# A change to a kernel

A Trainium2 kernel in Tile. Each change is traced through the code before it is run; then its result is given, and at the end why.

## The inputs

From the reference program:

~~~python
D_MODEL = 1024
BATCH = 1
SEQ = 1024
DEPTH = 1
DEC_BATCH = 8
DEC_SEQ = 4
PAST_LEN = 8192
PAGE_SIZE = 128
GM_WIDTH = D_MODEL
GM_GROUPS = 8
GM_GROUP_DIM = GM_WIDTH // GM_GROUPS
GM_CHUNK = 128
DN_HEADS = 8
DN_HEAD_DIM = D_MODEL // DN_HEADS
DN_WIDTH = DN_HEADS * DN_HEAD_DIM
DN_CONV = 4
DN_CHUNK = 64
D_FF = 2816
IN_COLS = 2 * GM_WIDTH + 4 * DN_WIDTH + 2 * DN_HEADS + 2 * D_MODEL
ALPHA = (2.0 * DEPTH) ** 0.25
BETA_INIT = (8.0 * DEPTH) ** -0.25
LN_EPS = 1e-5
RMS_EPS = 1e-6
kernel_name = 'hybrid_gmlp_gdn_macaron_deepnorm_step'
_first_inputs = setup_inputs
_narrow_inputs = setup_inputs
~~~

The reference program's inputs, by name, type and shape:

~~~text
x_prompt: float32 [1, 1024, 1024]
x_sample: float32 [8, 4, 1024]
state_conv: float32 [1, 8, 3, 3072]
state_ssm: float32 [1, 8, 8, 128, 128]
ffn1_w_up: float32 [1, 1024, 5632]
ffn1_w_down: float32 [1, 2816, 1024]
ln1_g: float32 [1, 1024]
ln1_b: float32 [1, 1024]
w_in: float32 [1, 1024, 8208]
b_in: float32 [1, 8208]
gm_v_g: float32 [1, 1024]
gm_v_b: float32 [1, 1024]
gm_w_s: float32 [1, 8, 128, 128]
gm_b_s: float32 [1, 8, 128]
dn_conv_w: float32 [1, 4, 3072]
dn_a_log: float32 [1, 8]
dn_dt_bias: float32 [1, 8]
dn_norm_w: float32 [1, 128]
w_branch_a: float32 [1, 1024, 1024]
w_branch_b: float32 [1, 1024, 1024]
w_out: float32 [1, 1024, 1024]
ln2_g: float32 [1, 1024]
ln2_b: float32 [1, 1024]
ffn2_w_up: float32 [1, 1024, 5632]
ffn2_w_down: float32 [1, 2816, 1024]
ln3_g: float32 [1, 1024]
ln3_b: float32 [1, 1024]
~~~

## The kernel

This version passes the check below. Parts that the changes do not touch are left out, as marked.

~~~python
import math
from collections import deque
from contextlib import ExitStack
import numpy as np
import concourse.bacc as bacc
import concourse.bass as bass
import concourse.tile as tile
from concourse import mybir
from concourse.bass_utils import run_bass_kernel_spmd
F32 = mybir.dt.float32
F32R = mybir.dt.float32r
I32 = mybir.dt.int32
AF = mybir.ActivationFunctionType
ALU = mybir.AluOpType
AX = mybir.AxisListType
PSUM = bass.MemoryType.PSUM
DRAM = bass.MemoryType.DRAM
P = 128
NT = 1056
NP = 1024
C = 352
NC = 3
KT = 8
NFF = 22
# ... lines 25 to 33 stand in the diff
PLN = 0
PB = 48
PCW = PB + 64
# ... lines 37 to 51 left out
    same = s // 4 == t // 4
# ... lines 53 to 63 left out
def pack(inp):
# ... lines 65 to 91 left out
    sc = a["state_conv"][0]
    sc = np.concatenate([sc[:, :, 1024:2048], sc[:, :, :1024], sc[:, :, 2048:]], 2)
# ... lines 94 to 100 left out
def unpack(r):
# ... lines 102 to 106 left out
    sp = np.asarray(r["sp"]).transpose(1, 0, 2).reshape(1, 1, 8, P, P)
# ... lines 108 to 114 left out
        self.end = 0.0
# ... lines 116 to 137 left out
class Act:
# ... lines 139 to 148 left out
    def hi(self, k, c, n=1):
        return self.tile("h", c)[:, k * C:(k + n) * C]
    def lo(self, k, c, n=1):
        return self.tile("l", c)[:, k * C:(k + n) * C]
class Stream:
# ... lines 154 to 164 left out
    def split_to(self, n):
        k, nc = self.k, self.k.nc
        while self.ns < min(n, len(self.specs)):
            i = self.ns
            self.load_to(i + 1)
            k.cur = k.pet
            _, w, sc = self.specs[i]
            raw = self.raw.pop(i)
            hi = k.row(f"wh{i}", F32R, w)
            lo = k.row(f"wl{i}", F32R, w)
            if sc == 1.0:
                nc.scalar.copy(hi, raw)
                k.tt(lo, raw, hi.bitcast(F32), ALU.subtract, 2.0)
            else:
                nc.scalar.activation(hi, raw, AF.Copy, scale=sc)
                nc.vector.scalar_tensor_tensor(out=lo, in0=raw, scalar=sc, in1=hi.bitcast(F32), op0=ALU.mult, op1=ALU.subtract)
            self.parts[i] = (hi, lo)
            self.ns += 1
    def get(self, i):
        self.split_to(i + 1)
        return self.parts[i]
class Kern:
    def __init__(self, nc, tc, I, O, scratch=None):
        self.cur = 0.0
        self.nc, self.tc, self.I, self.O = Core(self, nc), tc, I, O
        self.dbg = scratch or {}
        self.pend = []
        self.lanes = {}
# ... lines 193 to 198 stand in the diff
        return self.rows.tile([P, w], dt, name=f"{name}_{self.n}", tag="row")
    def small(self, name, w=C, dt=F32):
        self.n += 1
        return self.smalls.tile([P, w], dt, name=f"{name}_{self.n}", tag="sm")
    def tiny(self, name, w):
        self.n += 1
        return self.tinies.tile([P, w], F32, name=f"{name}_{self.n}", tag="ty")
    def big(self, name, w=4 * NT):
        self.n += 1
        return self.bigs.tile([P, w], F32, name=f"{name}_{self.n}", tag="big")
    def ps(self, name="ps"):
        self.n += 1
        return self.psum.tile([P, 512], F32, name=f"{name}_{self.n}", tag="ps")
# ... lines 212 to 214 left out
        return self.dram.tile(list(shape), F32, name="scr_" + name)
    def const(self, name, shape, dt=F32):
        return self.consts.tile(list(shape), dt, name=name)
    def tt(self, out, in0, in1, op, slack=0.4):
        v, g = self.nc.vector, self.nc.gpsimd
        n = 1
        for d in out.shape[1:]:
            n *= d
        tv, tg = max(v.end, self.cur) + 0.1 + n * 1.04e-3, max(g.end, self.cur) + 0.12 + n * 2.2e-3
        (g if tg < tv + slack else v).tensor_tensor(out=out, in0=in0, in1=in1, op=op)
    def flush(self):
        p, self.pend = self.pend, []
        for f in p:
            self.cur = self.pet
            f()
    def add_bg(self, g, lane=None, delay=0.0):
        if lane is None:
            self.n += 1
            lane = f"lane{self.n}"
        self.lanes.setdefault(lane, deque()).append([g, self.pet + delay])
        return g
    def later(self, delay, f):
        def g():
            f()
            return
            yield
        self.add_bg(g(), None, delay)
    def step(self, lane):
        q = self.lanes[lane]
        e = q[0]
        if e[1] > self.pet:
            return
        self.cur = self.pet
        try:
            d = next(e[0])
            e[1] = max(self.cur, self.pet) + (0.3 if d is None else d)
        except StopIteration:
            q.popleft()
            if q:
                q[0][1] = max(q[0][1], self.pet)
            else:
                del self.lanes[lane]
    def tick(self):
        for lane in list(self.lanes):
# ... lines 259 to 269 stand in the diff
            self.tick()
    def piece(self, mm, evac):
        mm()
        self.flush()
        if evac is not None:
            self.pend.append(evac)
    def pe(self, n, t):
        self.pet += n * t
        self.cur = max(self.cur, self.pet)
    def mm3(self, ps, ui_lhs, rhs, ks, m=P):
# ... lines 280 to 291 left out
    def unit_piece(self, ui, X, c, evac, m=P):
        hi, lo = self.st.get(ui)
        w = hi.shape[1] // KT
        ps = self.ps()
# ... lines 296 to 320 left out
    def ln_gen(self, c, which, emit):
# ... lines 322 to 327 left out
        sq = []
# ... lines 329 to 355 left out
        for i, (o, n) in enumerate(((0, 128), (128, 128), (256, 96))):
# ... lines 357 to 359 left out
        for h in range(2):
            a = self.acc4(h, c)
            v.tensor_tensor(out=a, in0=a, in1=rs[:, :C].unsqueeze(1).to_broadcast([P, 4, C]), op=ALU.mult)
            for s in range(2):
                for f in range(4 * h, 4 * h + 4):
# ... lines 365 to 370 stand in the diff
    DOWNS = [(2 * g, 2 * g + 1) for g in range(9)] + [(18,), (19, 20, 21)]
    def ffn_specs(self, i):
        out = []
        def up(j):
            for kind, o in (("a", 0), ("g", NFF)):
                out.append((self.I[f"wu{i}"][o + j].rearrange("p k c -> p (k c)"), 1024, 1.0, (kind, j)))
        for g, js in enumerate(self.DOWNS):
            for j in js:
# ... lines 379 to 383 left out
    def ffn(self, base, X, wait, last):
        nc = self.nc
        specs = self.specs
        at = {}
# ... lines 388 to 393 left out
        def up(j, c):
            if j not in H:
                H[j] = (self.row(f"hh{j}", F32R), self.row(f"hl{j}", F32R))
            hold = {}
            def ev_a(ps):
                hold["a"] = ps
            def ev_g(pg):
                pa = hold["a"]
# ... lines 402 to 423 left out
        for g, js in enumerate(self.DOWNS):
# ... lines 425 to 457 left out
        for c in range(NC):
            for f in range(KT):
# ... lines 460 to 462 left out
            self.pend.append(lambda c=c: last(c))
        return at["d", 21] + 1
    def mix_specs(self):
        I = self.I
# ... lines 467 to 474 stand in the diff
                out.append((I[kind][j].rearrange("p k c -> p (k c)"), 1024, 1.0, (n, j)))
        for c in range(NC):
            for j in range(8):
                out.append((I["wo"][j].rearrange("p k c -> p (k c)"), 1024, 0.5, ("o", c * 8 + j)))
        return out
    def block(self, keys, X, evac, major=False, wait=None, done=None, start=None):
        st, at = self.st, self.at
        if major:
            st.split_to(at[keys[0]] + 2)
            for c in range(NC):
                if wait:
                    wait(c)
                for i, key in enumerate(keys):
                    if c == 0:
                        st.split_to(at[key] + 2)
                        st.load_to(at[key] + 4)
                        if start:
                            start(key)
                    self.unit_piece(at[key], X, c, lambda ps, key=key, c=c: evac(key, c, ps), 16 if key[0] == "bd" else P)
                if done:
                    self.pend.append(lambda c=c: done(c))
        else:
            for key in keys:
                st.split_to(at[key] + 1)
                st.load_to(at[key] + 3)
                if start:
                    start(key)
                for c in range(NC):
                    self.unit_piece(at[key], X, c, lambda ps, key=key, c=c: evac(key, c, ps))
                    if c == 0:
                        st.split_to(at[key] + 2)
                        st.load_to(at[key] + 4)
    def bias(self, u):
        return self.prm[:, PB + u:PB + u + 1]
    def bd_gen(self, bdf):
        nc, con = self.nc, self.const
# ... lines 511 to 521 left out
        def t3(name):
# ... lines 523 to 526 left out
        xx = t3("xx")
# ... lines 528 to 531 left out
        nc.scalar.activation(ex, ab, AF.Exp, scale=-1.0)
# ... lines 533 to 581 left out
        pt = self.ps("gt")
# ... lines 583 to 585 left out
        gr = self.small("gr", 160)
        v.tensor_copy(gr[0:64, 0:P], pt[0:64, 0:P])
# ... lines 588 to 594 stand in the diff
        pc = self.row(f"pc{un}", F32, NP)
        self.n += 1
        sx = self.tinies.tile([P, 56], F32, name=f"sx{un}_{self.n}", tag="sx", bufs=6).rearrange("p (b x) -> p b x", x=7)
# ... lines 598 to 601 left out
    def conv_evac(self, pc, un, c, ps):
        a, b = self.nc.scalar.activation, self.bias(un)
# ... lines 604 to 625 left out
        nc.scalar.activation(th, acc, AF.Tanh, scale=0.5)
        yield
        nc.vector.scalar_tensor_tensor(out=acc, in0=th, scalar=1.0, in1=acc, op0=ALU.add, op1=ALU.mult)
    def tr8(self, src):
        nc = self.nc
        pa, pb = self.ps("ta"), self.ps("tb")
# ... lines 632 to 635 left out
    def mm8(self, lhs, rhs):
        nc = self.nc
        pa, pb = self.ps("ma"), self.ps("mb")
        for n in range(8):
            nc.tensor.matmul((pa, pb)[n // 4][:, (n % 4) * P:(n % 4 + 1) * P], lhs[:, n * P:(n + 1) * P], rhs[:, n * P:(n + 1) * P],
                             start=True, stop=True)
        self.pe(8, 0.218)
        return pa, pb
    def halves(self, x):
        return x[:, 0:512], x[:, 512:1024]
    def v3(self, x):
        return x.rearrange("p (n j) -> p n j", j=P)
    def bc(self, col, n0=0, n=8):
        return col[:, n0:n0 + n].unsqueeze(2).to_broadcast([P, n, P])
# ... lines 650 to 653 left out
    def k_gen(self, h, pc):
# ... lines 655 to 659 left out
        A = [hb[:, i * 1024:(i + 1) * 1024] for i in range(4)]
# ... lines 661 to 671 left out
        pa, pb = self.tr8(acc)
# ... lines 673 to 676 left out
        kt = A[1]
# ... lines 678 to 681 left out
        pa, pb = self.mm8(acc, acc)
        sp, rk = self.tiny("sp", 8), self.tiny("rk", 8)
# ... lines 684 to 692 left out
        kp = A[3]
# ... lines 694 to 698 left out
    def q_gen(self, h, pc):
# ... lines 700 to 703 left out
        k, gb, e2 = self.row("kr", F32, 1024), self.row("gb", F32, 1024), self.row("e2", F32, 1024)
# ... lines 705 to 708 left out
        pa, pb = self.tr8(acc)
# ... lines 710 to 715 left out
        pa, pb = self.mm8(k, acc)
# ... lines 717 to 737 left out
    def v_gen(self, h, pc):
        nc = self.nc
        acc = self.row(f"v{h}")
        yield from self.conv(pc, 16 + h, acc)
        yield
        pa, pb = self.tr8(acc)
        nc.sync.dma_start(self.scks[:, h, 64:96], acc[:, 1024:1056])
        yield
        vt = self.row("vt", F32, 1024)
        for i, x in enumerate((pa, pb)):
# ... lines 748 to 753 stand in the diff
        while self.kdone < 8:
            yield 1.0
        yield 4.0
        Ab, Tb = self.big("sA", 4096), self.big("sT", 4096)
        for h in range(8):
            for s in range(2):
                p0 = h * 16 + s * 8
                nc.sync.dma_start(Ab[p0:p0 + 8, :].rearrange("n (i j) -> n i j", j=64),
                                  self.scN[h, s * 64:(s + 1) * 64, :, s * 64:(s + 1) * 64].rearrange("i n j -> n i j"))
        nc.gpsimd.memset(Tb, 0.0)
        nc.gpsimd.memset(Tb[:, 0:4096:65], 1.0)
        A, T = Ab.rearrange("p (i j) -> p i j", j=64), Tb.rearrange("p (c j) -> p c j", j=64)
        yield 8.0
        cost = 0.0
        m0, m1 = self.row("sP", F32, 1024), self.row("sQ", F32, 1024)
        def prod(e, i, c0, o, m):
            n, w = min(16, i - c0), i - c0
            x = m[:, o:o + n * w].rearrange("p (c j) -> p c j", j=w)
            e.tensor_tensor(out=x, in0=T[:, c0:c0 + n, c0:i], in1=A[:, i, c0:i].unsqueeze(1).to_broadcast([P, n, w]), op=ALU.mult)
            return c0, n, x
        def fold(i, c0, n, x):
# ... lines 775 to 782 stand in the diff
                fold(i, *b1)
            if v.end > self.pet + 1.5:
                yield -1.0
        for s in range(4):
            nc.scalar.copy(A[:, s * 16:(s + 1) * 16, :], T[:, :, s * 16:(s + 1) * 16].rearrange("p c j -> p j c"))
# ... lines 788 to 791 left out
    def comb_gen(self, h):
        nc = self.nc
        while not self.solved:
            yield 1.0
        tt = self.row(f"tt{h}", F32, 1024)
        t3 = self.v3(tt)
        b4 = self.scT.rearrange("(h s n) (j i) -> h s j n i", s=2, n=8, i=64)
        bn = self.scTn.rearrange("(h s n) (j i) -> h s j n i", s=2, n=8, i=64)
        for s in range(2):
            nc.sync.dma_start(t3[s * 64:(s + 1) * 64, :, s * 64:(s + 1) * 64], b4[h, s])
# ... lines 802 to 816 stand in the diff
        for n in range(8):
            nc.tensor.matmul(px[0:64, n * 64:(n + 1) * 64], tn[0:64, n * 64:(n + 1) * 64], xx[0:64, n * 64:(n + 1) * 64],
                             start=True, stop=True)
        self.pe(8, 0.15)
        yield
        nc.scalar.copy(t3[0:64, :, 64:128], px[0:64].rearrange("p (n j) -> p n j", j=64))
        yield
        nc.vector.tensor_tensor(out=t3, in0=t3, in1=self.bc(self.brk[:, h, :]), op=ALU.mult)
        yield
        nc.sync.dma_start(self.sctt[:, :, h, :].rearrange("n p j -> p n j"), t3)
        self.combed += 1
    def scan_load(self, c):
# ... lines 829 to 878 stand in the diff
        nc.sync.dma_start(self.v3(z), self.scz[:, :, c * P:(c + 1) * P].rearrange("h p t -> p h t"))
        po = self.ps("oa"), self.ps("ob")
        for h in range(8):
            o = po[h // 4][:, (h % 4) * P:(h % 4 + 1) * P]
            sl = slice(h * P, (h + 1) * P)
# ... lines 884 to 891 stand in the diff
        pt = self.ps("pt"), self.ps("pt")
        for h in range(8):
            nc.tensor.transpose(pt[h // 4][:, (h % 4) * P:(h % 4 + 1) * P], on[:, h * P:(h + 1) * P], self.ident)
        self.pe(8, 0.107)
        yield
        for i, x in enumerate(pt):
            zz = self.halves(z)[i]
            nc.vector.scalar_tensor_tensor(out=zz, in0=x, scalar=self.nwh, in1=zz, op0=ALU.mult, op1=ALU.mult)
        yield
        nc.sync.dma_start(self.scyb[:, :, c * P:(c + 1) * P].rearrange("h p t -> p h t"), self.v3(z))
    def o_norm(self, po, m, on, eq):
# ... lines 903 to 915 stand in the diff
            v.tensor_tensor(out=self.v3(on)[0:m, 4 * i:4 * i + 4], in0=self.v3(po[i])[0:m], in1=self.bc(y, 4 * i, 4)[0:m], op=ALU.mult)
    def sample_gen(self, i):
        nc = self.nc
# ... lines 919 to 924 stand in the diff
            nc.sync.dma_start(r.rearrange("p (b x) -> p b x", b=2), self.I["s0"][b:b + 2, :, hs, :].rearrange("b p h j -> p b (h j)"))
            S0 += [r[:, 0:512], r[:, 512:1024]]
# ... lines 927 to 932 stand in the diff
        sq = self.row("ssq", F32, 512)
        for g, (dst, off) in enumerate(((kt, 0), (None, 32), (vt, 64))):
# ... lines 935 to 939 left out
            if g < 2:
                nc.scalar.activation(sq[0:32], pt[0:32], AF.Square)
# ... lines 942 to 947 left out
        v.tensor_scalar(out=x[0:32], in0=self.ssk[0:32, hs, 8], scalar1=4e-6, scalar2=None, op0=ALU.add)
        v.reciprocal(t[0:32], x[0:32])
        br = self.brk[0:32, hs, 8]
        v.tensor_tensor(out=br, in0=self.beta[0:32, 8, hs], in1=t[0:32], op=ALU.mult)
# ... lines 952 to 954 left out
        self.tt(self.v3(vt)[0:32], self.v3(vt)[0:32], x[0:32].unsqueeze(2).to_broadcast(b4), ALU.mult)
        eqs = self.tiny("seq", 4)
# ... lines 957 to 965 stand in the diff
            return self.cst[0:32, o:o + 32].unsqueeze(1).to_broadcast(m4)
        v.tensor_tensor(out=d3[1], in0=d3[0], in1=mask(CM1S), op=ALU.add)
        v.tensor_tensor(out=d3[2], in0=d3[0], in1=mask(CM2S), op=ALU.add)
        nc.scalar.activation(d3[1], d3[1], AF.Exp)
        nc.scalar.activation(d3[2], d3[2], AF.Exp, scale=-1.0)
# ... lines 971 to 982 left out
        N, qk = d3[1], d3[2]
# ... lines 984 to 1039 left out
        W = kS[0:32, 0:512]
        nc.scalar.copy(W, pw[0:32])
        yield
        po = self.ps("so")
        for h in range(4):
            mm(po[0:32, h * P:(h + 1) * P], qk[:, h, :], W[:, h * P:(h + 1) * P], start=True, stop=False)
            mm(po[0:32, h * P:(h + 1) * P], ident[0:32, 0:32], qS[:, h * P:(h + 1) * P], start=False, stop=True)
        self.pe(8, 0.218)
# ... lines 1048 to 1053 stand in the diff
        pt = self.ps("spt")
        for h in range(4):
            tr(pt[:, h * 32:(h + 1) * 32], on[0:32, h * P:(h + 1) * P], ident[0:32, 0:32])
# ... lines 1057 to 1060 left out
        nc.sync.dma_start(self.scyb[hs, :, 1024:1056].rearrange("h p t -> p h t"), zs.rearrange("p (h t) -> p h t", t=32))
        eT = self.eTots.rearrange("p (b h) -> p b h", b=8)
        for h in range(4):
# ... lines 1064 to 1068 left out
            for b in range(8):
                mm(pu[b // 4][:, (b % 4) * P:(b % 4 + 1) * P], km[0:32, b * P:(b + 1) * P], W[:, h * P:(h + 1) * P],
# ... lines 1071 to 1073 left out
            for b in range(8):
                s = S0[b][:, h * P:(h + 1) * P]
                v.scalar_tensor_tensor(out=s, in0=s, scalar=eT[:, b, 4 * i + h:4 * i + h + 1], in1=pu[b // 4][:, (b % 4) * P:(b % 4 + 1) * P],
                                       op0=ALU.mult, op1=ALU.add)
# ... lines 1078 to 1093 stand in the diff
        yield
        for n in range(8):
            nc.scalar.copy(vtm[n][:, j * P:(j + 1) * P], (pa, pb)[n // 4][:, (n % 4) * P:(n % 4 + 1) * P])
        nc.scalar.copy(vtm[8][0:32, j * P:(j + 1) * P], ps[0:32, 0:P])
    def gvln_gen(self, vtm, hold):
        nc = self.nc
        v = nc.vector
# ... lines 1101 to 1106 stand in the diff
        m3 = mv.rearrange("p (n x) -> p n x", x=2)
        v.memset(mv, 1.0)
        for n in range(9):
            m = P if n < 8 else 32
            st = self.tiny("bst", 12)
            for i in range(2):
                v.bn_stats(out=st[0:m, i * 6:(i + 1) * 6], in_=vtm[n][0:m, i * 512:(i + 1) * 512])
            v.bn_aggr(out=m3[0:m, n, :], in_=st[0:m].rearrange("p (a b) -> p a b", a=2))
            yield -0.5
        vx, vy, vt = self.tiny("vx", 9), self.tiny("vy", 9), self.tiny("vt", 9)
# ... lines 1117 to 1141 left out
    def mix_gen(self, g, vtm, hold, out):
        nc = self.nc
        pa, pb, pc = self.ps("xa"), self.ps("xb"), self.ps("xc")
        sl = slice(g * P, (g + 1) * P)
        for n in range(8):
            nc.tensor.matmul((pa, pb)[n // 4][:, (n % 4) * P:(n % 4 + 1) * P], vtm[n][:, sl], hold["ws"][:, sl], start=True, stop=True)
        nc.tensor.matmul(pc[:, 0:32], vtm[8][0:32, sl], hold["wss"][0:32, g, :], start=True, stop=True)
        self.pe(9, 0.218)
        yield
        bs = hold["bs"][:, sl]
        for i, x in enumerate((pa, pb)):
            nc.vector.tensor_tensor(out=self.v3(out[:, i * 512:(i + 1) * 512]), in0=self.v3(x),
# ... lines 1154 to 1159 stand in the diff
        v = nc.vector
        self.at = {s[3]: i for i, s in enumerate(self.specs) if i >= base}
        d3 = lambda n, a, b, p=P: con(n, [p, a, b])
        self.beta = d3("beta", 9, 8)
# ... lines 1164 to 1170 stand in the diff
        nc.sync.dma_start(bbd, I["bbd"])
        hbias = con("hb", [P, 24])
        v.tensor_scalar(out=hbias, in0=self.prm[:, PB + UGA:PB + UGA + 24], scalar1=0.5, scalar2=None, op0=ALU.mult)
        nwh = self.nwh = con("nwh", [P, 1])
# ... lines 1175 to 1177 left out
        sc = self.scr
        self.scG, self.scGs = sc("G", (64, P)), sc("Gs", (8, 32))
        for n in ("kp", "kt", "qp", "qk", "vt", "tt"):
            setattr(self, "sc" + n, sc(n, (8, P, 8, P)))
        self.scN = sc("N", (8, P, 8, P))
# ... lines 1183 to 1185 left out
        self.scz, self.scyb = sc("z", (8, P, NT)), sc("yb", (8, P, NT))
        scg = {n: sc(n, (8, P, NT)) for n in ("ga", "gb")}
        scya = sc("ya", (NC, P, KT, C))
        bdf = self.row("bdf")
        pcs = {}
        gts, hold, gens, mx, vtm = {}, {}, {}, {}, {}
        def start(key):
            kind, h = key
            if kind in "kqv":
                pcs[key] = self.conv_start({"k": 0, "q": 8, "v": 16}[kind] + h)
        def evac(key, c, ps):
            kind, h = key
# ... lines 1198 to 1202 left out
            un = {"k": 0, "q": 8, "v": 16}[kind] + h
            self.conv_evac(pcs[key], un, c, ps)
            if c == 2:
                pc = pcs.pop(key)
                f = {"k": self.k_gen, "q": self.q_gen, "v": self.v_gen}[kind]
                gens[key] = self.add_bg(f(h, pc), f"{kind}{h % 2}", 0.8)
        kqv = [(n, h) for n in "kqv" for h in range(8)]
        self.block([("bd", 0)] + kqv[:3], X, evac, major=True, wait=wait, start=start)
# ... lines 1211 to 1313 stand in the diff
            gens["b", c] = self.add_bg(load_split(YB, lambda c, k, n: self.scyb[k:k + n, :, c * C:(c + 1) * C].rearrange("k p n -> p k n"), c))
        def wait_of(k):
            def w(c):
                self.flush()
                if (k, c) not in gens:
                    return
                self.drain(gens[k, c])
# ... lines 1321 to 1331 stand in the diff
            for f in range(8):
                self.split_x(MM, f, c, mv(f, c))
                if f % 4 == 3:
                    yield
            for i in range(2):
                nc.sync.dma_start(M[i].rearrange("p (k n) -> p k n", k=4)[:, :, c * C:(c + 1) * C], x1s[c, :, 4 * i:4 * i + 4, :])
# ... lines 1338 to 1342 left out
        self.block(pb[:3], YB, evac_p, major=True, wait=wait_of("b"), start=start_p)
# ... lines 1344 to 1347 left out
        for c in range(NC):
            self.flush()
            self.drain(gens["m", c])
# ... lines 1351 to 1359 left out
            self.pend.append(lambda c=c: last(c))
        return self.at["o", 23] + 1
    def build(self, ctx, upto="all"):
        nc, tc, I, O = self.nc, self.tc, self.I, self.O
        e = ctx.enter_context
        e(tc.manual_schedule())
        self.consts = e(tc.tile_pool(name="consts", bufs=1))
        self.rows = e(tc.tile_pool(name="rows", bufs=NROWS))
# ... lines 1368 to 1374 stand in the diff
        n1 = len(self.specs)
        self.specs += self.mix_specs()
        n2 = len(self.specs)
# ... lines 1378 to 1380 left out
        elif upto == "mix":
# ... lines 1382 to 1386 left out
        X = Act(self, "x")
# ... lines 1388 to 1397 left out
        def wait_x(c):
            for g in range(4):
                lo, hi = (t.rearrange("p (k n) -> p k n", k=2) for t in (X.lo(2 * g, c, 2), X.hi(2 * g, c, 2)))
# ... lines 1401 to 1404 left out
        gens = {}
        def waiter(w):
            def f(c):
                self.flush()
                self.drain(gens[w, c])
# ... lines 1410 to 1435 left out
        n = self.ffn(0, X, wait_x, laster(0, emit1))
        X.drop()
        self.flush()
        if upto == "ffn1":
            self.drain_all()
# ... lines 1441 to 1443 left out
        if upto == "mix":
            self.drain_all()
# ... lines 1446 to 1448 left out
        self.drain_all()
def make(nc, ins, outs, upto="all", scratch=None):
    I = {n: nc.dram_tensor("in_" + n, a.shape, mybir.dt.from_np(a.dtype), kind="ExternalInput").ap() for n, a in ins.items()}
    O = {n: nc.dram_tensor("out_" + n, s, F32, kind="ExternalOutput").ap() for n, s in outs.items()}
# ... lines 1453 to 1460 left out
~~~

## The check

Each version is built for the chip and then run in the instruction-level simulator with its race detector on. The run must end, and the outputs must be finite and agree with the reference within bounds. A version can fail by a data race, a semaphore race, a deadlock, NaN or inf, wrong values, a read of memory that it has not written, or a refusal by the build. The simulator fills memory that was never written with NaN and refuses most reads of bytes that still belong to an earlier tile. Tile gives a tile its slot at its first write; tiles of one tag take their slots in the order in which the code first writes them, while other ready work may be reordered; a deadlock over slots is found when the kernel is built. The race detector takes semaphore waits and drains, with what follows from them, as order. Queue order serves between TensorE's matmuls and transposes, except in the row-tile case below; on another engine it does not order a compute instruction's write after an earlier compute instruction's read, whatever the distance. It also counts as data races, when nothing orders them, two engines on one PSUM bank and 32-partition quadrant, reads included; two matmuls from different row tiles of one tiling mode into one bank and quadrant; and two Pool instructions in which different Q7 cores both read or both write the same 16 partitions, the cores being counted from each operand's start partition. A wait on an engine's compute instruction covers its earlier compute instructions. Most reads of SBUF or PSUM bytes last written under another tensor's name are refused, padding included.

## Change 1, to the kernel above

~~~diff
--- before.py
+++ after.py
@@ -25,9 +25,10 @@
 NH = 8
 NCH = 8
 ALPHA = 2.0 ** 0.25
-NROWS = 20
-NSMALL = 8
+NROWS = 21
+NSMALL = 7
 GC = math.sqrt(2.0 / math.pi)
+GA = 4
 CI, CU, CO, CM1, CM2, CU4, CO4, CM1S, CM2S, CBM = 0, 128, 256, 384, 512, 640, 672, 704, 736, 768
 CW = 776
 UK, UQ, UV, UU, UGA, UGB, UZ = 0, 8, 16, 24, 32, 40, 48
@@ -193,6 +194,7 @@
         self.pet = 0.0
         self.ssum = {}
         self.gdone, self.solved, self.combed, self.kdone, self.qdone = False, False, 0, 0, 0
+        self.sct, self.scw, self.scn, self.vdone, self.zdone = {}, {}, {}, 0, 0
         self.n = 0
     def row(self, name, dt=F32, w=NT):
         self.n += 1
@@ -259,11 +261,12 @@
             if lane in self.lanes:
                 self.step(lane)
     def drain(self, g):
-        for lane in list(self.lanes):
-            if any(g is e[0] for e in self.lanes[lane]):
-                while lane in self.lanes and any(g is e[0] for e in self.lanes[lane]):
-                    self.pet = max(self.pet, self.lanes[lane][0][1])
-                    self.step(lane)
+        while True:
+            q = [q for q in self.lanes.values() if any(g is e[0] for e in q)]
+            if not q:
+                return
+            self.pet = max(self.pet, q[0][0][1])
+            self.tick()
     def drain_all(self):
         while self.lanes:
             self.pet = max(self.pet, min(q[0][1] for q in self.lanes.values()))
@@ -365,6 +368,10 @@
                     o = PLN + which * 16 + f
                     emit(s, f, c, self.accv(f, c), self.prm[:, o:o + 1], self.prm[:, o + 8:o + 9])
                 yield -0.5
+    def split_to(self, t):
+        hi, lo, x = t
+        self.nc.scalar.copy(hi, x)
+        self.tt(lo, x, hi.bitcast(F32), ALU.subtract)
     def split_x(self, X, f, c, x32):
         self.nc.scalar.copy(X.hi(f, c), x32)
         self.tt(X.lo(f, c), x32, X.hi(f, c).bitcast(F32), ALU.subtract)
@@ -467,8 +474,10 @@
         out = [(I["wbd"].rearrange("p k c -> p (k c)"), 128, 1.0, ("bd", 0))]
         def wm(kind, u0, j):
             out.append((I["wm"][u0 + j].rearrange("p k c -> p (k c)"), 1024, 1.0, (kind, j)))
-        for kind, u0 in (("k", 0), ("q", 8), ("v", 16), ("gv", 56), ("z", 48), ("u", 24), ("ga", 32), ("gb", 40)):
-            for j in range(8):
+        for kind, u0, js in (("k", 0, range(8)), ("q", 8, range(8)), ("v", 16, range(8)), ("z", 48, range(8)),
+                             ("ga", 32, range(GA)), ("gv", 56, range(8)), ("ga", 32, range(GA, 8)), ("u", 24, range(8)),
+                             ("gb", 40, range(8))):
+            for j in js:
                 wm(kind, u0, j)
         for kind, n in (("wba", "pa"), ("wbb", "pb")):
             for j in range(8):
@@ -588,7 +597,6 @@
         v.tensor_copy(gr[0:8, P:P + 32], pt[0:8, P:P + 32])
         nc.sync.dma_start(self.scG, gr[0:64, 0:P])
         nc.sync.dma_start(self.scGs, gr[0:8, P:P + 32])
-        nc.sync.dma_start(self.Gbs, self.scGs.rearrange("h j -> (h j)").partition_broadcast(32))
         self.gdone = True
     def conv_start(self, un):
         nc = self.nc
@@ -748,6 +756,7 @@
             nc.vector.tensor_tensor(out=self.v3(self.halves(vt)[i]), in0=self.v3(x), in1=self.bc(self.rsi[:, h, :], 4 * i, 4), op=ALU.mult)
         yield
         nc.sync.dma_start(self.scvt[:, :, h, :].rearrange("n p j -> p n j"), self.v3(vt))
+        self.vdone += 1
     def solve_gen(self):
         nc = self.nc
         v = nc.vector
@@ -775,8 +784,13 @@
             v.tensor_reduce(out=T[:, c0:c0 + n, i:i + 1].rearrange("p c j -> p (c j)"), in_=x, axis=AX.X, op=ALU.add)
         for i in range(1, 64):
             b1 = prod(nc.gpsimd if i > 32 else v, i, 16, 0, m1) if i > 16 else None
-            fold(i, *prod(v, i, 0, 0, m0))
+            b0 = prod(v, i, 0, 0, m0)
+            if v.end > self.pet + 1.5:
+                yield -1.0
+            fold(i, *b0)
             late = [prod(v, i, c0, o, m0) for c0, o in ((32, 0), (48, 512)) if i > c0]
+            if late and v.end > self.pet + 1.5:
+                yield -1.0
             for b in late:
                 fold(i, *b)
             if b1:
@@ -802,15 +816,15 @@
         nc.gpsimd.memset(t3[64:128, :, 0:64], 0.0)
         tn = self.row(f"tn{h}", F32, 1024)
         nc.sync.dma_start(tn[0:64, 0:512].rearrange("p (n j) -> p n j", j=64), bn[h, 0])
-        nc.sync.dma_start(tn[64:128, 512:1024].rearrange("p (n j) -> p n j", j=64), self.scN[h, 64:128, :, 0:64])
+        nc.sync.dma_start(tn[64:128, 0:512].rearrange("p (n j) -> p n j", j=64), self.scN[h, 64:128, :, 0:64])
         yield 5.0
         px = self.ps("px")
         for n in range(8):
-            nc.tensor.matmul(px[0:64, n * 64:(n + 1) * 64], tn[64:128, 512 + n * 64:512 + (n + 1) * 64], t3[64:128, n, 64:128],
+            nc.tensor.matmul(px[0:64, n * 64:(n + 1) * 64], tn[64:128, n * 64:(n + 1) * 64], t3[64:128, n, 64:128],
                              start=True, stop=True)
         self.pe(8, 0.15)
         yield
-        xx = self.row("cx", F32, 512)
+        xx = tn[:, 512:1024]
         nc.scalar.copy(xx[0:64], px[0:64])
         yield
         px = self.ps("px")
@@ -829,50 +843,64 @@
         nc = self.nc
         b = self.big(f"sc{c}", 4096)
         t = [b[:, i * 1024:(i + 1) * 1024] for i in range(4)] + [self.row(f"sq{c}", F32, 1024), self.row(f"sk{c}", F32, 1024)]
-        for x, s in zip(t, (self.scvt, self.sctt, self.sckp, self.sckt, self.scqp, self.scqk)):
+        for x, s in zip(t[2:3] + t[:2] + t[3:], (self.sckp, self.scvt, self.sctt, self.sckt, self.scqp, self.scqk)):
             nc.sync.dma_start(x, s[c].rearrange("p h j -> p (h j)"))
-        return t
-    def scan_gen(self):
+        self.sct[c] = t
+    def mm4(self, lhs, rhs, g):
+        nc = self.nc
+        ps = self.ps("ma")
+        for i in range(4):
+            h = slice((4 * g + i) * P, (4 * g + i + 1) * P)
+            nc.tensor.matmul(ps[:, i * P:(i + 1) * P], lhs[:, h], rhs[:, h], start=True, stop=True)
+        self.pe(4, 0.218)
+        return ps
+    def scan_gen(self, g):
         nc = self.nc
         v = nc.vector
+        sl = slice(g * 512, (g + 1) * 512)
         S = None
         while self.combed < 8:
             yield 1.0
-        nxt = self.scan_load(0)
-        yield 6.0
+        if not self.sct:
+            self.scan_load(0)
+            self.scan_load(1)
+        yield 6.0 + 5.0 * g
         for c in range(8):
-            vt, tt, kp, kt, qp, qk = nxt
+            while c not in self.sct:
+                yield 0.5
+            vt, tt, kp, kt, qp, qk = self.sct[c]
             if c:
-                pa, pb = self.mm8(kp, S)
+                x = self.mm4(kp, S, g)
                 yield
-                for i, x in enumerate((pa, pb)):
-                    r = self.halves(vt)[i]
-                    v.scalar_tensor_tensor(out=r, in0=x, scalar=-1.0, in1=r, op0=ALU.mult, op1=ALU.add)
+                r = vt[:, sl]
+                v.scalar_tensor_tensor(out=r, in0=x, scalar=-1.0, in1=r, op0=ALU.mult, op1=ALU.add)
                 yield
-            pa, pb = self.mm8(tt, vt)
+            x = self.mm4(tt, vt, g)
             yield
-            W = self.row("W", F32, 1024)
-            for i, x in enumerate((pa, pb)):
-                nc.scalar.copy(self.halves(W)[i], x)
-            S2 = self.row("S", F32, 1024)
-            eT = self.eTot.rearrange("p (h n) -> p h n", h=8)[:, :, c]
+            if c not in self.scw:
+                self.scw[c] = self.row("W", F32, 1024), self.row("S", F32, 1024)
+            W, S2 = self.scw[c]
+            eT = self.eTot.rearrange("p (h n) -> p h n", h=8)[:, 4 * g:4 * g + 4, c]
             if c:
-                nc.gpsimd.tensor_tensor(out=self.v3(S2), in0=self.v3(S), in1=self.bc(eT), op=ALU.mult)
-            if c < 7:
-                nxt = self.scan_load(c + 1)
+                t = self.cur
+                nc.gpsimd.tensor_tensor(out=self.v3(S2[:, sl]), in0=self.v3(S[:, sl]), in1=self.bc(eT, 0, 4), op=ALU.mult)
+                self.cur = t
+            nc.scalar.copy(W[:, sl], x)
             yield
-            pa, pb = self.mm8(kt, W)
+            x = self.mm4(kt, W, g)
             yield
-            for i, x in enumerate((pa, pb)):
-                s = self.halves(S2)[i]
-                if c:
-                    v.tensor_tensor(out=s, in0=x, in1=s, op=ALU.add)
-                else:
-                    v.tensor_copy(s, x)
-            self.add_bg(self.o_gen(c, qp, qk, S, W), "o")
+            if c:
+                v.tensor_tensor(out=S2[:, sl], in0=x, in1=S2[:, sl], op=ALU.add)
+            else:
+                v.tensor_copy(S2[:, sl], x)
+            self.scn[c] = self.scn.get(c, 0) + 1
+            if self.scn[c] == 2:
+                self.add_bg(self.o_gen(c, qp, qk, S, W), "o")
+                if c < 6:
+                    self.scan_load(c + 2)
             S = S2
             yield
-        nc.sync.dma_start(self.O["sp"].rearrange("p h j -> p (h j)"), S)
+        nc.sync.dma_start(self.O["sp"].rearrange("p h j -> p (h j)")[:, sl], S[:, sl])
     def o_gen(self, c, qp, qk, S, W):
         nc = self.nc
         z = self.row("zr", F32, 1024)
@@ -884,8 +912,9 @@
             if c:
                 nc.tensor.matmul(o, qp[:, sl], S[:, sl], start=True, stop=False)
             nc.tensor.matmul(o, qk[:, sl], W[:, sl], start=(c == 0), stop=True)
-        self.pe(16, 0.218)
-        yield
+            if h % 2:
+                self.pe(4, 0.218)
+                yield
         on = self.row("on", F32, 1024)
         yield from self.o_norm(po, P, on, self.ssq[:, :, c])
         yield
@@ -903,13 +932,12 @@
         nc = self.nc
         v = nc.vector
         nb = len(po)
-        sq = self.row("osq", F32, nb * 512)
         nh = nb * 4
         ms, x, y, t = self.tiny("ms", nh), self.tiny("ox", nh), self.tiny("oy", nh), self.tiny("ot", nh)
-        for i in range(nb):
-            nc.scalar.activation(sq[0:m, i * 512:(i + 1) * 512], po[i][0:m], AF.Square)
-        yield
-        v.tensor_reduce(out=ms[0:m], in_=self.v3(sq)[0:m], axis=AX.X, op=ALU.add)
+        for i in range(nh):
+            j = self.small("sj", P)
+            nc.scalar.activation(j[0:m], po[i // 4][0:m, (i % 4) * P:(i % 4 + 1) * P], AF.Square, accum_out=ms[0:m, i:i + 1])
+        yield
         v.scalar_tensor_tensor(out=x[0:m], in0=ms[0:m], scalar=1.0 / 128, in1=eq[0:m], op0=ALU.mult, op1=ALU.add)
         self.rsqrt(y[0:m], x[0:m], t[0:m])
         for i in range(nb):
@@ -919,6 +947,8 @@
         v = nc.vector
         mm, tr, ident = nc.tensor.matmul, nc.tensor.transpose, self.ident
         hs = slice(4 * i, 4 * i + 4)
+        while self.vdone < 8:
+            yield 1.0
         S0 = []
         for b in range(0, 8, 2):
             r = self.row(f"s0{b}", F32, 1024)
@@ -927,6 +957,8 @@
         ks = self.row("ks", F32, 384)
         nc.sync.dma_start(ks, self.scks[:, hs, :].rearrange("p h x -> p (h x)"))
         ksq = ks.rearrange("p (h x) -> p h x", x=96)
+        D = self.row("Ds", F32, 896)
+        nc.sync.dma_start(D[0:32, 768:896], self.scGs[hs, :].rearrange("h j -> (h j)").partition_broadcast(32))
         yield 4.0
         kv = self.row("kv", F32, 1024)
         kt, vt = self.halves(kv)
@@ -957,9 +989,8 @@
         v.tensor_scalar(out=eqs[0:32], in0=self.ssq[0:32, hs, 8], scalar1=4e-6, scalar2=1.28e-4, op0=ALU.add, op1=ALU.mult)
         self.tt(self.v3(kt)[0:32], self.v3(kt)[0:32], self.eGls[:, hs].unsqueeze(2).to_broadcast(b4), ALU.mult)
         yield
-        D = self.row("Ds", F32, 768)
         d3 = [D[0:32, n * 128:(n + 1) * 128].rearrange("p (h j) -> p h j", j=32) for n in range(6)]
-        gb = self.Gbs.rearrange("p (h j) -> p h j", j=32)[:, hs, :]
+        gb = D[0:32, 768:896].rearrange("p (h j) -> p h j", j=32)
         m4 = [32, 4, 32]
         v.tensor_tensor(out=d3[0], in0=self.Gs[:, hs].unsqueeze(2).to_broadcast(m4), in1=gb, op=ALU.subtract)
         def mask(o):
@@ -1048,6 +1079,8 @@
         yield
         on = self.row("ons", F32, 512)
         yield from self.o_norm((po,), 32, on, eqs)
+        while self.zdone < 3 * (4 * i + 4):
+            yield 1.0
         zs = self.small("zs", P)
         nc.sync.dma_start(zs.rearrange("p (h t) -> p h t", t=32), self.scz[hs, :, 1024:1056].rearrange("h p t -> p h t"))
         yield
@@ -1078,16 +1111,23 @@
         yield
         for b in range(8):
             nc.sync.dma_start(self.O["ss"][b, :, hs, :].rearrange("p h j -> p (h j)"), S0[b])
-    def gelu2(self, out, ps, b):
-        nc = self.nc
+    def biased(self, ps, b):
         x, s = self.small("gx"), self.small("gq")
-        nc.scalar.activation(x, ps[:, 0:C], AF.Identity, bias=b)
-        nc.scalar.activation(s, x, AF.Square, scale=math.sqrt(0.044715))
+        self.nc.scalar.activation(x, ps[:, 0:C], AF.Identity, bias=b)
+        self.nc.scalar.activation(s, x, AF.Square, scale=math.sqrt(0.044715))
+        return x, s
+    def gelu2(self, x, s, out=None):
+        nc = self.nc
         nc.vector.scalar_tensor_tensor(out=s, in0=s, scalar=1.0, in1=x, op0=ALU.add, op1=ALU.mult)
+        yield
         nc.scalar.activation(s, s, AF.Tanh, scale=GC)
-        nc.vector.scalar_tensor_tensor(out=out, in0=s, scalar=1.0, in1=x, op0=ALU.add, op1=ALU.mult)
-    def gv_gen(self, j, gt, vtm):
-        nc = self.nc
+        yield
+        nc.vector.scalar_tensor_tensor(out=s if out is None else out, in0=s, scalar=1.0, in1=x, op0=ALU.add, op1=ALU.mult)
+    def gv_gen(self, j, gts, vtm):
+        nc = self.nc
+        while gts.get(("n", j), 0) < 3:
+            yield 0.5
+        gt = gts[j]
         pa, pb = self.tr8(gt)
         ps = self.ps("tc")
         nc.tensor.transpose(ps[0:32, 0:P], gt[:, 1024:1056], self.ident)
@@ -1101,6 +1141,7 @@
         gr, br = self.row("gr", F32, 1024), self.row("br", F32, 1024)
         nc.sync.dma_start(gr, self.I["rows"][0, RGG:RGG + 1024].partition_broadcast(P))
         nc.sync.dma_start(br, self.I["rows"][0, RGB:RGB + 1024].partition_broadcast(P))
+        yield
         while "vtm" not in hold:
             yield 1.0
         mv = self.tiny("mv", 18)
@@ -1154,6 +1195,7 @@
                                     in1=bs.unsqueeze(1).to_broadcast([P, 4, P]), op=ALU.add)
         nc.vector.tensor_tensor(out=out[:, 1024:1056].rearrange("p (b t) -> p b t", t=4), in0=pc[:, 0:32].rearrange("p (b t) -> p b t", t=4),
                                 in1=bs[:, 0:4].unsqueeze(1).to_broadcast([P, 8, 4]), op=ALU.add)
+        hold["mixed"] = g + 1
     def mixer(self, base, X, wait, last, x1s):
         nc = self.nc
         I, con = self.I, self.const
@@ -1164,7 +1206,6 @@
         self.ssk, self.ssq, self.brk, self.rsi = (d3(n, 8, 9) for n in ("ssk", "ssq", "brk", "rsi"))
         self.Gt, self.eGl, self.eTot, self.eTots = (con(n, [P, 64]) for n in ("Gt", "eGl", "eTot", "eTots"))
         self.Gs, self.eGls, self.eGs = (con(n, [32, 8]) for n in ("Gs", "eGls", "eGs"))
-        self.Gbs = con("Gbs", [32, 256])
         self.rdt = con("rdt", [P, 16])
         bbd = con("bbd", [16, 1])
         nc.sync.dma_start(self.rdt, I["rows"][0, RAL:RAL + 16].partition_broadcast(P))
@@ -1211,103 +1252,116 @@
         gens["rsi"] = self.add_bg(self.rsi_gen())
         gens["solve"] = self.add_bg(self.solve_gen(), "delta")
         self.block(kqv[3:], X, evac, start=start)
+        def z_gen(j, c, z, t):
+            v.scalar_tensor_tensor(out=z, in0=t, scalar=1.0, in1=z, op0=ALU.add, op1=ALU.mult)
+            yield
+            nc.sync.dma_start(self.scz[j, :, c * C:(c + 1) * C], z)
+            self.zdone += 1
+        def evac_z(key, c, ps):
+            j = key[1]
+            z, t = self.small("z"), self.small("tz")
+            nc.scalar.activation(z, ps[:, 0:C], AF.Identity, bias=self.bias(UZ + j))
+            nc.scalar.activation(t, ps[:, 0:C], AF.Tanh, scale=0.5, bias=hbias[:, 16 + j:17 + j])
+            self.add_bg(z_gen(j, c, z, t), None, 0.8)
+        def evac_g(key, c, ps):
+            kind, j = key
+            t = self.small("tg")
+            i = (0 if kind == "ga" else 8) + j
+            nc.scalar.activation(t, ps[:, 0:C], AF.Tanh, scale=0.5, bias=hbias[:, i:i + 1])
+            self.later(0.8, lambda: nc.sync.dma_start(scg[kind][j, :, c * C:(c + 1) * C], t))
+        sg = [self.add_bg(self.sample_gen(i), "samp") for i in range(2)]
+        self.block([("z", j) for j in range(8)], X, evac_z)
+        self.block([("ga", j) for j in range(GA)], X, evac_g)
+        self.flush()
+        self.drain(sg[1])
+        cb = [self.add_bg(self.comb_gen(h), "comb") for h in range(8)]
+        def gt_gen(j, c, x, t):
+            yield from self.gelu2(x, t, gts[j][:, c * C:(c + 1) * C])
+            gts["n", j] = gts.get(("n", j), 0) + 1
         def evac_gv(key, c, ps):
             kind, j = key
             if c == 0:
                 gts[j] = self.row(f"gt{j}")
-            self.gelu2(gts[j][:, c * C:(c + 1) * C], ps, self.bias(56 + j))
+            self.add_bg(gt_gen(j, c, *self.biased(ps, self.bias(56 + j))), None, 1.0)
             if c == 2:
                 if not vtm:
-                    for h in range(8):
-                        self.drain(gens["v", h])
                     vtm.update({n: self.row(f"vtm{n}", F32, 1024) for n in range(9)})
-                gens["gv", j] = self.add_bg(self.gv_gen(j, gts.pop(j), vtm), "gv", 3.0)
+                gens["gv", j] = self.add_bg(self.gv_gen(j, gts, vtm), "gv", 1.0)
         self.block([("gv", j) for j in range(8)], X, evac_gv)
         gens["ln"] = self.add_bg(self.gvln_gen(vtm, hold))
+        def gv_done():
+            hold["vtm"] = 1
+            return
+            yield
+        self.flush()
+        self.add_bg(gv_done(), "gv")
+        self.block([("ga", j) for j in range(GA, 8)], X, evac_g)
+        self.flush()
+        self.drain(gens["solve"])
+        self.drain(gens["ln"])
+        self.drain(cb[7])
+        def u_gen(j, c, x, u):
+            yield from self.gelu2(x, u)
+            while hold["mixed"] <= j:
+                yield 0.5
+            v.scalar_tensor_tensor(out=u, in0=mx[j][:, c * C:(c + 1) * C], scalar=0.5, in1=u, op0=ALU.mult, op1=ALU.mult)
+            yield
+            nc.sync.dma_start(scya[c, :, j, :], u)
         def evac_u(key, c, ps):
-            j = key[1]
-            u = self.small("u2")
-            self.gelu2(u, ps, self.bias(UU + j))
-            if c == 0:
-                if j == 0:
-                    hold["u0"] = 1
-                self.drain(gens["x", j])
-            m = mx[j][:, c * C:(c + 1) * C]
-            y = self.small("ya")
-            v.scalar_tensor_tensor(out=y, in0=m, scalar=0.5, in1=u, op0=ALU.mult, op1=ALU.mult)
-            self.later(0.8, lambda: nc.sync.dma_start(scya[c, :, j, :], y))
+            self.add_bg(u_gen(key[1], c, *self.biased(ps, self.bias(UU + key[1]))), None, 1.0)
+        hold["mixed"] = 0
         def mix(j):
             if j < 8:
                 mx[j] = self.row(f"mx{j}")
                 gens["x", j] = self.add_bg(self.mix_gen(j, vtm, hold, mx[j]), "mix")
         def start_u(key):
             mix(key[1] + 1)
-        def evac_z(key, c, ps):
-            j = key[1]
-            z, t = self.small("z"), self.small("tz")
-            nc.scalar.activation(z, ps[:, 0:C], AF.Identity, bias=self.bias(UZ + j))
-            nc.scalar.activation(t, ps[:, 0:C], AF.Tanh, scale=0.5, bias=hbias[:, 16 + j:17 + j])
-            v.scalar_tensor_tensor(out=z, in0=t, scalar=1.0, in1=z, op0=ALU.add, op1=ALU.mult)
-            self.later(1.5, lambda: nc.sync.dma_start(self.scz[j, :, c * C:(c + 1) * C], z))
-        def gv_done():
-            hold["vtm"] = 1
-            return
-            yield
-        self.flush()
-        self.add_bg(gv_done(), "gv")
-        self.block([("z", j) for j in range(8)], X, evac_z)
-        self.flush()
-        self.drain(gens["solve"])
-        self.drain(gens["ln"])
         mix(0)
         self.block([("u", j) for j in range(8)], X, evac_u, start=start_u)
         self.flush()
-        vtm.clear(), mx.clear(), hold.clear()
-        for h in range(8):
-            self.add_bg(self.comb_gen(h), f"comb{h % 3}")
-        self.add_bg(self.scan_gen(), "delta")
-        def evac_g(key, c, ps):
-            kind, j = key
-            t = self.small("tg")
-            i = (0 if kind == "ga" else 8) + j
-            nc.scalar.activation(t, ps[:, 0:C], AF.Tanh, scale=0.5, bias=hbias[:, i:i + 1])
-            self.later(0.8, lambda: nc.sync.dma_start(scg[kind][j, :, c * C:(c + 1) * C], t))
+        self.drain_all()
+        for g in range(2):
+            self.add_bg(self.scan_gen(g), f"scan{g}")
         def load_split(Y, src, c):
-            t = [(k, min(3, KT - k), self.row("yr")) for k in range(0, KT, 3)]
-            for k, n, x in t:
-                nc.sync.dma_start(x[:, 0:n * C].rearrange("p (k n) -> p k n", k=n), src(c, k, n))
-            yield 5.0
-            for k, n, x in t:
-                hi, lo, x = Y.hi(k, c, n), Y.lo(k, c, n), x[:, 0:n * C]
-                nc.scalar.copy(hi, x)
-                self.tt(lo, x, hi.bitcast(F32), ALU.subtract)
-                yield -0.5
+            t = []
+            for k in range(0, KT, 3):
+                n = min(3, KT - k)
+                x = self.row("yr")[:, 0:n * C]
+                nc.sync.dma_start(x.rearrange("p (k n) -> p k n", k=n), src(c, k, n))
+                t.append((Y.hi(k, c, n), Y.lo(k, c, n), x))
+                if k:
+                    yield 4.0 if k == 3 else -0.5
+                    self.split_to(t.pop(0))
+            yield 3.0
+            for x in t:
+                self.split_to(x)
         YB, YA = Act(self, "yb"), Act(self, "ya")
         def done_g(c):
             gens["a", c] = self.add_bg(load_split(YA, lambda c, k, n: scya[c, :, k:k + n, :], c))
-        gk = [(n, j) for n in ("ga", "gb") for j in range(8)]
-        self.block(gk[:13], X, evac_g)
-        self.flush()
-        self.drain_all()
-        self.block(gk[13:], X, evac_g, major=True, done=done_g)
+        self.block([("gb", j) for j in range(5)], X, evac_g)
+        self.block([("gb", j) for j in range(5, 8)], X, evac_g, major=True, done=done_g)
         X.drop()
-        M = [self.big("m0"), self.big("m1")]
+        M = []
         tg = {}
+        scpa = sc("pa", (8, P, NT))
         def mv(f, c):
             return M[f // 4][:, (f % 4) * NT + c * C:(f % 4) * NT + (c + 1) * C]
         def start_p(key):
             kind, j = key
-            tg[key] = self.row(f"tg{kind}{j}")
-            nc.sync.dma_start(tg[key], scg["g" + kind[1]][j])
+            tg[key] = [self.row(f"tg{kind}{j}")]
+            nc.sync.dma_start(tg[key][0], scg["g" + kind[1]][j])
+            if kind == "pb":
+                tg[key].append(self.row(f"pa{j}"))
+                nc.sync.dma_start(tg[key][1], scpa[j])
         def evac_p(key, c, ps):
             kind, j = key
-            t = tg[key][:, c * C:(c + 1) * C]
-            if kind == "pa":
-                v.scalar_tensor_tensor(out=mv(j, c), in0=t, scalar=1.0, in1=ps[:, 0:C], op0=ALU.add, op1=ALU.mult)
-            else:
-                u = self.small("pm")
-                v.scalar_tensor_tensor(out=u, in0=t, scalar=1.0, in1=ps[:, 0:C], op0=ALU.add, op1=ALU.mult)
-                self.tt(mv(j, c), mv(j, c), u, ALU.add, 1.0)
+            t = tg[key][0][:, c * C:(c + 1) * C]
+            v.scalar_tensor_tensor(out=t, in0=t, scalar=1.0, in1=ps[:, 0:C], op0=ALU.add, op1=ALU.mult)
+            if kind == "pb":
+                self.tt(mv(j, c), t, tg[key][1][:, c * C:(c + 1) * C], ALU.add, 1.0)
+            elif c == 2:
+                x = tg[key][0]
+                self.later(1.0, lambda: nc.sync.dma_start(scpa[j], x))
             if c == 2:
                 tg.pop(key)
         def done_a(c):
@@ -1321,11 +1375,11 @@
             return w
         pb, pa = [("pb", j) for j in range(8)], [("pa", j) for j in range(8)]
         self.block(pa[:3], YA, evac_p, major=True, wait=wait_of("a"), start=start_p)
-        sg = [self.add_bg(self.sample_gen(i), "samp") for i in range(2)]
         self.block(pa[3:5], YA, evac_p, start=start_p)
         self.flush()
-        self.drain(sg[1])
+        self.drain_all()
         self.block(pa[5:], YA, evac_p, major=True, done=done_a, start=start_p)
+        M += [self.big("m0"), self.big("m1")]
         YA.drop()
         MM = Act(self, "mm")
         def m_gen(c):
@@ -1368,7 +1422,7 @@
         self.bigs = e(tc.tile_pool(name="bigs", bufs=2))
         self.acts = e(tc.tile_pool(name="acts", bufs=6))
         self.smalls = e(tc.tile_pool(name="smalls", bufs=NSMALL))
-        self.tinies = e(tc.tile_pool(name="tinies", bufs=16))
+        self.tinies = e(tc.tile_pool(name="tinies", bufs=11))
         self.psum = e(tc.tile_pool(name="psum", bufs=8, space=PSUM))
         self.dram = e(tc.tile_pool(name="dram", bufs=1, space=DRAM))
         self.specs = self.ffn_specs(1)
~~~

### Trace

1. Hunks in order.
- Constants: rows 20→21, smalls 8→7, `GA = 4`.
- New state: `sct`, `scw`, `scn`, `vdone`, `zdone`.
- `drain` ticks every lane.
- New `Kern.split_to`.
- Weight specs reordered.
- `Gbs` const and its DMA removed.
- `v_gen` counts `vdone`.
- Solver yields more often.
- `comb_gen`: `tn` lower half moves to columns 0:512, and `xx` becomes `tn[:, 512:1024]`.
- Scan split into two groups of four heads, with shared loads, W and S.
- `o_gen` yields inside its matmuls.
- `o_norm` uses `accum_out`.
- `sample_gen` waits on `vdone` and `zdone`, and its G row sits in `D`.
- gelu becomes a generator.
- `mixer` reordered; pa results pass through DRAM `scpa`.
- tinies 16→11.

2. Spec order against block order. Specs give k, q, v, z, ga0-3, gv, ga4-7, u, gb, then pa, pb. Blocks run z, `range(GA)`, gv, `range(GA, 8)`, u, gb 0-4, gb 5-7, pa, pb. `Stream.split_to` walks indices upward, and these agree item by item. `Kern.split_to(t)` is a method of another class, and `block` calls `st.split_to`, so no name collides.

3. Can the new `drain` spin for ever?
- It moves `pet` to the head time of g's lane, then ticks all lanes, so waits served by other lanes progress.
- `drain(sg[1])` needs `vdone` 8 and `zdone` 24. All z pieces are evacuated before it, because the ga block and `self.flush()` precede it. 8 heads × 3 chunks give 24, and `3 * (4 * 1 + 4)` is 24.
- `drain(gens["ln"])` needs `hold["vtm"]`, set by `gv_done` at the end of lane "gv", added beforehand.
- `drain(cb[7])` needs `solved`, and the solve was drained just before.
- u pieces wait on `hold["mixed"] <= j`; `mix(0)` runs before the block and `mix(j+1)` at each start.
Each wait has a supplier already queued.

4. `sample_gen` now runs much earlier. Who writes its inputs?
- `scks` v columns: `v_gen` issues the DMA before `self.vdone += 1`.
- The k and q columns come from generators queued eight or more units earlier on other lanes. `vdone` does not count them; the bodies that write them are left out. The margin is about eight units of PE time.
- `scGs`: written in `bd_gen`, far earlier.
- `scz`: read after the `zdone` wait; `z_gen` issues its DMA before counting.
- `D[0:32, 768:896]` receives 4×32 = 128 values. The six `d3` blocks end at column 768, so nothing overlaps, and 896 is the width.

5. `comb_gen`. Is each operand still aligned and written?
- The first matmul reads `tn[64:128, n*64...]`, filled by the DMA into `tn[64:128, 0:512]`, and `t3[64:128]`; both start at partition 64.
- Its result goes to `xx[0:64]`, which is `tn[0:64, 512:1024]`.
- The second reads `tn[0:64, 0:512]`, from the `bn` DMA, and `xx[0:64]`. The unwritten `tn[64:128, 512:]` is never read.
- The two products use different row tiles, but the second `px` is another PSUM tile, and the first is live until its copy has finished. Two live tiles never share a bank, and a reused slot waits for the copy's release.

6. The scan, by hand. At c=0, group 0 loads c=0 and c=1: two bigs, four rows.
- The first group to arrive makes `scw[0]`. Each group writes its own 512 columns of W and S by `W[:, sl]` and `S2[:, sl]`.
- When `scn[0]` is 2, both groups have issued their last reads of vt, tt, kp, kt, and `scan_load(2)` takes the big slot of c=0.
- At c=3, a fast group stops at `while c not in self.sct` until chunk 1 is finished by both, so no big is written before its readers are issued.
- At c=6 and c=7 there is no load, since `c < 6`; chunk 7 was loaded at c=5.
- `o_gen(c, qp, qk, S, W)` takes S of the preceding chunk, the shared full tile, both halves written because c's second group has finished.
- `z[2:3] + z[:2] + z[3:]` pairs kp, vt, tt, kt, qp, qk with their sources correctly.
- `eT` is `4 * g:4 * g + 4`, and `bc(eT, 0, 4)` matches `v3(S2[:, sl])` at [128, 4, 128]. The GpSimd product has SBUF operands only.

7. PSUM in `o_gen`. With yields between head pairs, can a start flag wipe an open sum? The Trainium skill's PSUM page says the first matmul's flag clears the bank's bits, not its data. Each head opens and closes before the next begins in `po`, and other lanes own other banks. Finished columns stay intact.

8. `o_norm`. `sj` is written and never read, so its slot frees after the activation. `ms` gets columns 0 to nh-1, all of which `x` reads. The ScalarE accumulator adds results along the free dimension, 128 elements here, which is the same sum as the old reduction. Each column gets one activation.

9. gelu and u. `s = (s+1)*x`, tanh, then `(s+1)*x` written onto `s`: same-address in place, not a shifted overlap. `u_gen` multiplies by `mx` and 0.5 and stores to `scya`. `gv_gen` waits for three counts before transposing all 1056 columns. `drain_all` before the scans puts every `scya` write ahead of its reads.

10. pa through DRAM. `evac_p` forms `(t+1)*ps` in the tg row, and after c=2 the row goes to `scpa[j]`. pb's `start_p` loads `scpa[j]`: 0-4 were flushed by `drain_all`; 5-7 are queued with delay 1.0, and pb5 starts several units later. `M` is filled in place by `M += `, before any pb evacuation calls `mv`, and after the scan's bigs are done.

11. Slots, the tight spot.
- gv end: vtm 9, gr and br 2, one or two gt, stream about 6, comb 2 (tt, tn; the solver's two rows are dead once `solved`). That is 20 or 21 against 21.
- Scan beside gb: stream 6, sq and sk 4 to 6, W and S about 5, zr and on 2, so 17 to 19.
- If the scan ran on into the major gb block, where the stream reaches about 10, it would exceed 21. Eight chunks of six short yields against five units of 15 long pieces suggest it ends earlier.
- pb major: stream 10, tg and pa 6, yr 2 or 3: 19.
- Smalls: x and s per piece, at most three pieces at once fit in 7.
- Tinies: `o_norm` needs four plus `eqs`, gvln about five; k and q counts are partly left out.
The printed lines show no certain overflow.

12. Space: one more row adds 4224 bytes; one small less (1408), `Gbs` (1024) and five tinies offset most of it. Growth is small and the total is not formable.

13. Weighing. No access without a writer, wrong index or illegal operand was found. The main risk is a slot deadlock in rows, smalls or tinies if a background lane lags. The riskiest new access is the early sample read of `scz` and `scks`, closed by `while self.zdone < 3 * (4 * i + 4)` and, for v, `while self.vdone < 8`. The forecast is that the version passes, with deadlock as the chief alternative.

Verdict before the run: it passes the check (chance of passing: 70 in 100).

### Result

The version deadlocked.

~~~text
DeadlockException: Deadlock detected!
Tile W_2168_15619 (needed by I-15622, InstTensorCopy from kernel.py::131) is waiting for a slot of tag 'row' of pool 'rows' (bufs=21); all of that tag's slots are held by S_2095_15257, S_2108_15345, S_2144_15477, S_2169_15620, W_2107_15344, W_2143_15476, sk1_2083_15183, sk2_2106_15331, sk3_2142_15462, sk4_2161_15593, sq1_2082_15182, sq2_2105_15330, sq3_2141_15461, sq4_2160_15592, w127_2115_15363, w128_2164_15608, wh125_2113_15359, wh126_2162_15604, wl125_2114_15360, wl126_2163_15605, zr_2155_15571.
If the tiles on a line above must be live at the same time, raise bufs= for their tag or give some of them another tag.
  line 1512, in kernel: make(nc, ins, OUTS)
  line 1507, in make: with tile.TileContext(nc) as tc, ExitStack() as ctx:
~~~

## Trying a fix

Step 11 counted four to six sq/sk rows and about five W and S rows, on the premise that the output lane keeps up. The message names no certain unit beyond w125 to w128, which by the spec order are gb2 to gb5. It shows scan chunk 3 wanting W_2168 while `o_gen(1)` is unfinished (zr_2155, S_2095, W_2107, sq1, sk1) and `o_gen(2)` is queued behind it (S_2108, W_2143, sq2, sk2). The line `self.scan_load(c + 2)` has already taken pairs 3 and 4. That is 8 sq/sk, 4 S, 2 W, 1 zr and 6 stream rows: 21 of 21. Nothing paces the scan by lane "o". A bound on that lag is needed. Step 11's other overlap, scan beside the three-unit gb block with about 10 stream rows, needs closing too.

~~~diff
--- before.py
+++ after.py
@@ -196,4 +196,5 @@
         self.gdone, self.solved, self.combed, self.kdone, self.qdone = False, False, 0, 0, 0
         self.sct, self.scw, self.scn, self.vdone, self.zdone = {}, {}, {}, 0, 0
+        self.odone = 0
         self.n = 0
     def row(self, name, dt=F32, w=NT):
@@ -867,5 +868,5 @@
         yield 6.0 + 5.0 * g
         for c in range(8):
-            while c not in self.sct:
+            while c not in self.sct or self.odone < c - 1:
                 yield 0.5
             vt, tt, kp, kt, qp, qk = self.sct[c]
@@ -929,4 +930,5 @@
         yield
         nc.sync.dma_start(self.scyb[:, :, c * P:(c + 1) * P].rearrange("h p t -> p h t"), self.v3(z))
+        self.odone += 1
     def o_norm(self, po, m, on, eq):
         nc = self.nc
@@ -1340,4 +1342,6 @@
             gens["a", c] = self.add_bg(load_split(YA, lambda c, k, n: scya[c, :, k:k + n, :], c))
         self.block([("gb", j) for j in range(5)], X, evac_g)
+        self.flush()
+        self.drain_all()
         self.block([("gb", j) for j in range(5, 8)], X, evac_g, major=True, done=done_g)
         X.drop()
~~~

Chunk c now starts only after `o_gen(c - 2)` ends, so the scan holds at most 8 sq/sk, 3 S, 2 W and 1 zr; `on` comes after the output matmuls. With 6 stream rows that is 20 of 21. The wait is served by lane "o", already queued. The drain keeps the scan out of the 10-row stream. The remaining risk is a hidden fault in later rows, partly left-out lines or the early sample reads, so a pass is likelier than not. Chance of passing: 66 in 100.

The patched version passed the check.

The run confirms that the version builds and passes the check; it was not run on a chip. The wait on `self.odone` cures the fault and gives up some lead of the scan over its output. The added `self.drain_all()` ends the scan's overlap with the last gb and pa units; no run tested either addition alone, so that the wait is what removes the reported deadlock rests on the row count, and the first cause's "gb2 to gb5" rests on left-out lines of `ffn_specs`. `sample_gen` still counts no k or q heads.

## Why change 1 failed

The deciding rule, slots given at first write in code order, is stated under "The check": with `tc.manual_schedule()` holding every engine to the written order, a W cannot wait for later reads that would free a row when those reads stand behind work that needs W. Before the change, the scan loaded one chunk ahead and `o_gen` with `o_norm` had five yields against six in a scan chunk. The change loads two chunks ahead, so one more `sq` and `sk` pair is already held when a chunk's W is written, and it made the yields eight against six, the likely cause of the lag. No wait protected the rows in either version.

On a chip. The build stops while the instructions are being ordered, so no program exists and nothing reaches a chip.

The trace in hindsight. Step 11 went wrong: "sq and sk 4 to 6, W and S about 5, zr and on 2, so 17 to 19". It assumed that `o_gen` keeps pace with the scan and never asked what makes the scan wait for it. With one output chunk unfinished and one queued, `sq` and `sk` need 8 rows, W and S need 7, `zr` 1 and the stream 6, which makes 22 against 21. Counting yields, eight against six, would have pointed to a growing backlog.

Step 6 closed reuse for the bigs alone; the `sq` and `sk` rows loaded by the same call outlive them, being read in `o_gen`. It also quotes `z[2:3] + z[:2] + z[3:]` where the code has `t[2:3] + t[:2] + t[3:]`. For the scan, step 11 looked for overflow only if it reached the major gb block; the patched version closes that overlap as well, but the overflow shown came before it. Step 13 named a lagging lane without testing it.

To carry over. When a change deepens a prefetch or adds yields to a consumer on its own lane, find the line that makes the producer wait for that consumer; if there is none, count the pool's slots at the largest backlog that the lanes allow; here one output chunk unfinished and another queued already need more than the pool has.
